# A change to a kernel

A Trainium2 kernel in raw Bass. Each change is traced through the code before it is run; then its result is given, and at the end why.

## The inputs

From the reference program:

~~~python
D_MODEL = 1024
BATCH = 1
SEQ = 256
DEPTH = 2
LRU_WIDTH = D_MODEL // 2
LRU_BLOCKS = 8
LRU_BLOCK = LRU_WIDTH // LRU_BLOCKS
CONV_WIDTH = 4
LRU_C = 8.0
RET_HEADS = 8
RET_DIM = 64
RET_WIDTH = RET_HEADS * RET_DIM
RET_CHUNK = 128
RET_THETA = 10000.0
AB_IN = 2 * LRU_WIDTH + 4 * RET_WIDTH
AB_OUT = LRU_WIDTH + RET_WIDTH
NSA_HEADS = 16
NSA_KV_GROUPS = 4
NSA_HEAD_DIM = 64
NSA_REP = NSA_HEADS // NSA_KV_GROUPS
KV_WIDTH = NSA_KV_GROUPS * NSA_HEAD_DIM
CMP_LEN = 32
CMP_STRIDE = 16
SLC_LEN = 64
SLC_TOPK = 16
WINDOW = 512
NSA_QBLOCK = 32
ROPE_THETA = 500000.0
ROT_DIM = NSA_HEAD_DIM // 4
NSA_IN = NSA_HEADS * NSA_HEAD_DIM + 6 * KV_WIDTH + 3 * NSA_HEADS
FFN_HIDDEN = ((8 * D_MODEL // 3 + 255) // 256) * 256
EPS = 1e-6
NEG = -1e30
BIG = 1e30
N_EVEN = (DEPTH + 1) // 2
N_ODD = DEPTH // 2
GRID_W = 64
CTX_LEN = 256
HEAD_DIM = 64
BRANCH_W = 256
N_BRANCH = 4
A_Q_HEADS = 4
A_KV_HEADS = 2
D_Q_HEADS = 4
D_KV_HEADS = 2
FNET_GROUPS = 4
SGU_GROUPS = 4
GROUP_W = 64
def setup_inputs(seed=0):
    out = dict(first_inputs(seed))
    for name, value in second_inputs(seed + 1).items():
        if name != "x":
            out[name + "_2"] = value
    return out
def setup_inputs(seed=0):
    import zlib
    import numpy as np
    out = dict(_drawn_inputs(seed))
    spreads = {}
    factors = {'attn_norm': 4.966,
     'conv_b': 2.922,
     'gate_a_b': 8.0,
     'gate_x_b': 8.0,
     'cmp_pe_k': 8.0,
     'cmp_pe_v': 32.118,
     'ffn_norm': 5.9,
     'final_norm': 5.69,
     'ctx_2': 4.615,
     'norm_w_2': 8.0,
     'b_ada_2': 3.622,
     'qn_a_2': 8.0,
     'kn_a_2': 8.0,
     'qn_d_2': 8.0,
     'kn_d_2': 8.0,
     'sink_d_2': 8.0,
     'b_sp_2': 8.0,
     'b_merge_2': 8.0}
    for name, (base, spread) in spreads.items():
        noise = np.random.default_rng([zlib.crc32(name.encode()), seed]).standard_normal(out[name].shape)
        drawn = base * np.exp(spread * noise) if base else spread * noise
        out[name] = jnp.asarray(drawn.astype(out[name].dtype))
    for name, factor in factors.items():
        out[name] = (out[name] * factor).astype(out[name].dtype)
    return out
~~~

## The kernel

This version passes the check below. Parts that the changes do not touch are left out, as marked.

~~~python
import numpy as np
import concourse.bass as bass
from concourse import mybir
from contextlib import ExitStack
import itertools
F32 = mybir.dt.float32
F32R = mybir.dt.float32r
BF16 = mybir.dt.bfloat16
ALU = mybir.AluOpType
ACT = mybir.ActivationFunctionType
AX = mybir.AxisListType
EPS = 1e-6
NSLOT = 3
FNET = 28, 31
SLOT = 2048
NSTAGE = 4
ARENA = 18608
HI, LO = 48, 112
SWAPPED = ("hq", "hk", "nks", "nkw", "nq0", "nq1", "nq2", "nq3", "k0", "k1")
# ... lines 20 to 22 left out
class Signal:
    def __init__(self, sem):
        self.sem, self.n, self.value = sem, 0, {}
    def tick(self, name=None):
        self.n += 1
        if name is not None:
            self.value[name] = self.n
        return self.sem, 1
    def mark(self, name):
        self.value[name] = self.n
    def now(self):
        return self.sem, self.n
    def of(self, name):
        return self.sem, self.value[name]
class Counting(Signal):
    def of(self, name):
        return self.sem, self.value.get(name, 1)
class Banks:
# ... lines 41 to 44 left out
        self.next, self.holds, self.turns = 0, [None] * 8, {}
    def take(self, name, n=1, among=None):
# ... lines 47 to 52 left out
        gone = {}
# ... lines 54 to 62 left out
    def emptied(self, name, signal):
        self.empty.setdefault(name, {})[signal.sem] = signal.n
# ... lines 65 to 84 left out
def build(nc, A, out):
    ctx = ExitStack()
    with ctx:
        def sb(name, cols, dt=F32):
            return ctx.enter_context(nc.sbuf_tensor(name, [128, cols], dt))
        def sem(name):
            return ctx.enter_context(nc.semaphore(name))
        PL, PN = _params_layout()
        CL, CN = _consts_layout()
# ... lines 94 to 98 left out
        ring = sb("ring", NSLOT * SLOT)
        par = sb("par", PN)
        con = sb("con", CN)
        sb("before_x", 88)
        X = sb("X", 4096)[:, :].rearrange("p (k n) -> p k n", k=8)
# ... lines 104 to 108 left out
        XH, XL = XX[:, 0], XX[:, 1]
# ... lines 110 to 112 left out
        MOD = sb("MOD", 100)
# ... lines 114 to 124 left out
        s_pe, s_ve, s_ac, s_gp = sem("tensor_did"), sem("vector_did"), sem("scalar_did"), sem("gpsimd_did")
        s_stage = [sem(f"stage_landed{j}") for j in range(NSTAGE)]
        s_hi, s_lo = sem("weight_high"), sem("weight_low")
        s_slot = [sem(f"ring_landed{i}") for i in range(NSLOT)]
        s_const = [sem(f"const_landed{i}") for i in range(6)]
        s_x = [sem(f"x_landed{i}") for i in range(4)]
        s_quarter = [sem(f"quarter_landed{i}") for i in range(4)]
# ... lines 132 to 137 stand in the diff
            return par[:, a:a + n]
        def C(name, i=0, n=None):
            a, m = CL[name]
            return con[:, a + i:a + (m if n is None else i + n)]
        def view(at, cols, shape=None, **dims):
            v = arena[:, at:at + cols]
            return v.rearrange(shape, **dims) if shape else v
        four, two = dict(shape="p (a n) -> p a n", a=4), dict(shape="p (a n) -> p a n", a=2)
        eight = dict(shape="p (a n) -> p a n", a=8)
        ident = C("ident")
        SQ0, SQ1 = view(0, 2048, **eight), view(2048, 2048, **eight)
        SQC = C("decay").rearrange("p (k n) -> p k n", k=8)
        RT = SM[:, 256:512]
        MODS = [MOD[:, 48 * l:48 * l + 48].rearrange("p (m v) -> p m v", v=2) for l in range(2)]
        first, cut = CL["bones2"][0] + 2, CL["decay"][0]
        NOW, CTX = slice(0, 256), slice(256, 512)
# ... lines 154 to 175 left out
        def quarter(j):
            src, raw, hi, lo, _ = half(j // 2)
            return [v[:, j % 2 * 512:j % 2 * 512 + 512] for v in (src, raw, hi, lo)]
        def load(e, m):
            src, raw, _, _, j = half(m)
# ... lines 181 to 185 left out
            e.dma_start(raw, src).then_inc(s_stage[j], 16)
        def high(e, m):
# ... lines 188 to 191 left out
            e.activation(hi, raw, ACT.Copy).then_inc(s_hi, 1)
# ... lines 193 to 205 left out
        class Chunk:
# ... lines 207 to 211 left out
            def arrive(self, e, k):
                m = 2 * self.n + 1 + (k >= self.blocks // 2)
                if m > self.come:
                    self.come = m
                    if m > 2:
# ... lines 217 to 223 stand in the diff
        def ring_load(e, rings, name, src):
            n, i, cols = rings.n, rings.n % NSLOT, src.shape[-1]
            rings.n += 1
            if n >= NSLOT:
                e.wait_ge(*(ve if n - NSLOT in ROWS else pe).of(f"ring{n - NSLOT}"))
            e.dma_start(ring[:, i * SLOT:i * SLOT + cols], src).then_inc(s_slot[i], 16)
        def ring_take(e, rings, cols, shape, **dims):
            while rings.n in ROWS:
                rings.n += 1
            n, i = rings.n, rings.n % NSLOT
            rings.n += 1
            e.wait_ge(s_slot[i], 16 * (n // NSLOT + 1))
            return ring[:, i * SLOT:i * SLOT + cols].rearrange(shape, **dims), n
        def tile(e, name, n=1, among=None):
            ap, gone = banks.take(name, n, among)
            for s, v in gone:
                e.wait_ge(s, v)
            return ap
        def product(e, dst, w, k, cols, xh, xl, start, stop, turned=False):
# ... lines 243 to 251 left out
        def features(e, dst, w, c, name, x=None, xs=NOW, parts=(XH, XL)):
            for k in range(8):
                if x:
                    x(k)
                last = product(e, dst, w, k, slice(c, c + 128), parts[0][:, k, xs], parts[1][:, k, xs], k == 0, k == 7)
            last.then_inc(*pe.tick(name))
        def rows(e, dst, w, t, cols, name, x=None, base=0, parts=(XH, XL)):
            xs = slice(base + t * 128, base + t * 128 + 128)
            for k in range(8):
                if x:
                    x(k)
                last = product(e, dst, w, k, cols, parts[0][:, k, xs], parts[1][:, k, xs], k == 0, k == 7, turned=True)
# ... lines 264 to 330 left out
        def adapted_vector(e, p, src, gain, shift, inv, t, xs, hold=None):
# ... lines 332 to 351 left out
        def run(*work):
            work = list(work)
            while work:
                work = [g for g in work if next(g, g) is not g]
        def meet(e, *names):
            for s, n in zip((pe, ve, ac, gp), names * 4):
                e.wait_ge(*s.of(n))
# ... lines 359 to 390 left out
        def parts_scalar(e, p, src, ready, ks=range(8)):
# ... lines 392 to 458 left out
        def hybrid_tensor(e, flow, rings):
# ... lines 460 to 531 left out
            rms = rms_tensor(e, "hn", H.cat, lambda k: (e.wait_ge(s_const[2], 16), e.wait_ge(*ac.of(f"hn.sq{k}"))))
# ... lines 533 to 694 left out
            e.tensor_tensor(H.cos, C("rcos"), RT, ALU.mult).then_inc(*ve.tick())
# ... lines 696 to 763 left out
        def hybrid_scalar(e, flow):
# ... lines 765 to 807 left out
            for t in range(4):
                e.wait_ge(*ve.of(f"h.xr{t // 2}"))
                e.activation(H.conv[:, t, :], H.xr[:, t, 0:256], ACT.Identity, scale=P("conv_w", t * 4),
                             bias=P("conv_b", t)).then_inc(*ac.tick(f"h.tap{t}"))
# ... lines 812 to 823 left out
            for j in range(2):
                for g, dst, bias in ((0, H.gr, "ga_b"), (1, H.gi, "gx_b")):
                    e.wait_ge(*pe.of(f"h.gate{g}{j}"))
                    for h in range(2):
                        e.activation(dst[:, 2 * j + h, :], banks[f"h.gate{g}{j}"][:, h * 256:(h + 1) * 256], ACT.Sigmoid,
                                     bias=P(bias, 2 * j + h)).then_inc(*ac.tick(f"h.gate{g}{j}"))
# ... lines 830 to 878 left out
        def hybrid_sync(e, flow, rings):
            xT = A["xT"].rearrange("p (k n) -> p k n", k=8)
            ms = list(flow.ahead())
            for j in range(4):
                e.dma_start(X[:, 2 * j:2 * j + 2, NOW], xT[:, 2 * j:2 * j + 2, :]).then_inc(s_x[j], 16)
                src, raw, _, _ = quarter(j)
# ... lines 885 to 898 left out
        def ffn_tensor(e, flow, l, beside):
            p = f"f{l}"
            rms = rms_tensor(e, p, SQ0, lambda k: e.wait_ge(*ac.of(f"{p}.sq{k}")))
# ... lines 902 to 928 left out
        def ffn_vector(e, flow, l, q, beside):
# ... lines 930 to 962 left out
            rows = iter([(t, v) for t in range(9, 14) for v in range(2)] if l == 0 else [])
# ... lines 964 to 966 left out
            for m in range(8):
# ... lines 968 to 974 left out
                e.tensor_tensor(X[:, m, NOW], banks[f"{p}.w2.{m}"][:, 0:256], X[:, m, NOW], ALU.add).then_inc(
# ... lines 976 to 982 left out
        def ffn_scalar(e, flow, l, q, beside):
            p = f"f{l}"
            def high(c):
                e.wait_ge(*ve.of(f"{p}.hh.{c}"))
                for k in (2 * c, 2 * c + 1):
                    e.activation(hidden(k)[:, 0, :], F.hh[c % 3][:, k % 2, :], ACT.Copy).then_inc(*ac.tick(f"{p}.yh{k}"))
            for c in range(11):
# ... lines 990 to 992 left out
                high_next(e, flow)
                if c == 0:
# ... lines 995 to 1013 stand in the diff
                    if m + j == 0:
                        high(10)
# ... lines 1016 to 1019 left out
                else:
# ... lines 1021 to 1023 left out
                    e.activation(SQ1[:, m, :], X[:, m, NOW], ACT.Square, scale=P("final_norm", m)).then_inc(
                        *ac.tick(f"n00.sq{m}"))
                next(beside, None)
            ac.mark(f"{p}.end")
# ... lines 1028 to 1037 stand in the diff
                e.tensor_tensor(F.sg[c % 3], F.sg[c % 3], spread(RT, 2, 256), ALU.mult).then_inc(*gp.tick(f"{p}.gate{c}"))
            for m in range(8):
                next(beside, None)
            gp.mark(f"{p}.end")
# ... lines 1042 to 1048 stand in the diff
                    e.dma_start(X[:, :, CTX], A["ctxT"].rearrange("p (k n) -> p k n", k=8)).then_inc(s_const[5], 16)
        class Unit:
# ... lines 1051 to 1077 left out
        def evenly(N, steps):
            return [-(-(n + 1) * steps // (N + 3)) + -n * steps // (N + 3) for n in range(N + 3)]
        def attend_tensor(e, p, units, S, T, scores, values, beside, steps, last=None, behind=iter(())):
            N, NT = len(units), len(T)
            def turn(n):
                u, s = units[n], probs(S, n, units[n])
                b = tile(e, f"{p}.turn{n}", 2 if u.nj * u.heads > 4 else 1, (4,))
                e.wait_ge(*ve.of(f"{p}.scaled{n}"))
                if u.packed:
                    t = e.transpose(b[0:u.kp, 0:128], s.rearrange("p q h j -> p (q h j)"), ident)
                for jt in range(0 if u.packed else u.nj):
                    for i in range(u.heads):
                        c = (jt * u.heads + i) * 128
                        t = e.transpose(b[0:u.kp, c:c + 128], s[:, i // u.hh, i % u.hh, jt * 128:jt * 128 + u.kp], ident)
                t.then_inc(*pe.tick(f"{p}.turn{n}"))
            scores(0)
            for n in range(N + 3):
                if n + 1 < N:
                    scores(n + 1)
                if n >= 3:
                    values(n - 3, T[(n - 3) % NT])
                for _ in range(steps[n]):
                    next(beside, None)
                if N - 1 <= n <= N and last:
                    last(n - N + 1)
                if 1 <= n <= N:
                    turn(n - 1)
                for _ in range(steps[n]):
                    next(behind, None)
            if last:
                last(2)
            run(beside)
            run(behind)
        def attend_vector(e, p, units, S, T, finish, beside, steps, share):
# ... lines 1112 to 1158 left out
        def turned(e, signal, p, n, u, T, a, z):
# ... lines 1160 to 1162 left out
            dst, src = T[n % len(T)][0:u.kp, a:z], banks[f"{p}.turn{n}"][0:u.kp, a:z]
            if signal is ve:
                e.tensor_copy(dst, src).then_inc(*ve.tick(f"{p}.turned{n}"))
                banks.emptied(f"{p}.turn{n}", ve)
            else:
                e.activation(dst, src, ACT.Copy).then_inc(*ac.tick(f"{p}.turned{n}"))
                banks.emptied(f"{p}.turn{n}", ac)
        def attend_scalar(e, p, units, S, T, beside, steps, share, done=lambda n: None):
            N = len(units)
            def exps(n):
                u, s, v = units[n], probs(S, n, units[n]), scored(p, n, units[n])
                nm, sm, se = [small(n, i, u) for i in range(3)]
                e.wait_ge(*ve.of(f"{p}.max{n}"))
                if n >= 3:
                    e.wait_ge(*pe.of(f"{p}.turn{n - 3}"))
                for q in range(2):
                    for h in range(u.hh):
                        rate = u.rate if isinstance(u.rate, float) else u.rate[:, q, h:h + 1]
                        e.activation(s[:, q, h, :], v[:, q, h, :], ACT.Exp, bias=nm[:, q, h:h + 1], scale=rate,
                                     accum_out=sm[:, q, h:h + 1]).then_inc(*ac.tick(f"{p}.exp{n}"))
                banks.emptied(f"{p}.score{n}", ac)
                if u.sink is not None:
                    e.activation(se, se, ACT.Exp).then_inc(*ac.tick(f"{p}.exp{n}"))
            for n in range(N + 3):
                if n < N:
                    exps(n)
                if n < N:
                    for _ in range(steps[n]):
                        next(beside, None)
                if n >= 3:
                    done(n - 3)
                if 1 <= n <= N:
                    u = units[n - 1]
                    turned(e, ac, p, n - 1, u, T, 0, min(u.turned, 512) if share else u.turned)
                if n >= N:
                    for _ in range(steps[n]):
# ... lines 1199 to 1212 stand in the diff
            if v == 0:
                e.wait_ge(*ac.of(f"m.rows{l}"))
# ... lines 1215 to 1217 left out
            e.scalar_tensor_tensor(out=(M.spent, w)[v], in0=w, scalar=1.0, in1=M.rows[:, v, :], op0=ALU.mult, op1=ALU.mult,
                                   accum_out=MODS[0][:, t, v:v + 1]).then_inc(*ve.tick(f"m.row{t}"))
            if v == 1 and t % 2 == 1:
# ... lines 1221 to 1285 stand in the diff
        N.bufk, N.bufv = [view(5120 + 960 * n, 960, "p (l n) -> p l n", l=16) for n in range(2)]
        N.vs, N.vw = [view(7040 + 512 * n, 512, "p (t c) -> p t c", t=2) for n in range(2)]
        N.ks, N.kw = [view(8064 + 512 * n, 512, **two) for n in range(2)]
        N.gk = view(10112, 60)
        N.kcT, N.kct = [view(10232 + 32 * n, 32, **two) for n in range(2)]
        N.gvp = view(13298, 656)
        N.vcs = view(10322, 512, "p (i d) -> p i d", i=8)
        N.Tc = view(10834, 128)
        N.gt = view(11090, 96, "p (t c) -> p t c", t=2)
        N.pe2 = view(11186, 64)
        N.S = [view(11250 + 1024 * n, 1024) for n in range(3)]
        N.w2 = view(14340, 128, "p (a c) -> p a c", a=2)
# ... lines 1298 to 1305 stand in the diff
        def nsa_value(n):
            it, t2, f, _ = N.at[n]
            return banks[f"n.value{it}{t2}{f}"][:, 0:256].rearrange("p (h n) -> p h n", h=2)
        N.part, N.value = nsa_part, nsa_value
# ... lines 1310 to 1321 left out
        def nsa_tensor(e, flow, rings):
            rms = rms_tensor(e, "nn", SQ0, lambda k: e.wait_ge(*ac.of(f"nn.sq{k}")))
# ... lines 1324 to 1376 left out
                at = 80 * i - 16 * (i % 4)
                t = e.matmul(b[0:64, i * 64:i * 64 + 64], N.gvp[:, at:at + 64], w2[:, 1, :], start=True, stop=True)
# ... lines 1379 to 1388 stand in the diff
                    e.wait_ge(*ve.of("nkc.roped"))
                    e.wait_ge(*gp.of("nkw.roped"))
# ... lines 1391 to 1394 left out
                scores_tensor(e, "n", n, N.units[n], lambda h: N.q[:, t2 * 4 + 2 * f + h, it * 128:it * 128 + 128],
                              (N.kcT, N.ks, N.kw)[br][:, t2, 0:N.units[n].J])
            held = {}
            def values(n, T):
# ... lines 1399 to 1420 left out
            def begin(j, ks):
# ... lines 1422 to 1424 left out
                for k in ks:
                    e.wait_ge(*ve.of(f"n.x{N.last[k // 2]}"))
                    t = product(e, held["b"][:, j * 512:j * 512 + 256], w, k, slice(j * 128, j * 128 + 128), XH[:, k, NOW],
                                XL[:, k, NOW], k == 0, k == 7)
                return t
# ... lines 1430 to 1436 stand in the diff
            held["out"].done()
            residual_tensor(e, flow, "n", "nsa_out", None, 1)
            pe.mark("n.end")
        def nsa_vector(e, flow):
            def blocks():
                e.wait_ge(s_pe2, 48)
                for src, dst, what in ((N.kc, N.bufk, 0), (N.vc, N.bufv, 1)):
                    for g in range(4):
                        r = slice((g % 2) * 64, (g % 2) * 64 + 64)
                        for a in range(2):
                            for lh in range(2):
# ... lines 1448 to 1451 left out
                                e.tensor_tensor(dst[a * 64:a * 64 + 64, lh * 8:lh * 8 + 8, g * 15:g * 15 + 15], sv[:, a],
                                                pv.to_broadcast([64, 8, 15]), ALU.add).then_inc(*ve.tick("n.blocks"))
                                yield
            rms, work = rms_vector(e, "nn"), blocks()
# ... lines 1456 to 1501 left out
            e.wait_ge(*gp.of("n.zero"))
# ... lines 1503 to 1509 left out
            kc = N.kcT[:, :, 0:15]
            e.tensor_tensor(kc, kc, spread(C("ecos"), 2, 15), ALU.mult).then_inc(*ve.tick())
# ... lines 1512 to 1529 stand in the diff
                    e.wait_ge(*ac.of(f"n.xh{n}"))
# ... lines 1531 to 1537 stand in the diff
            e.wait_ge(*pe.of("f0.end"))
            e.dma_start(N.pe2[0:64, :], A["pe"]).then_inc(s_pe2, 16)
            e.dma_start(N.pe2[64:128, :], A["pe"]).then_inc(s_pe2, 16)
            e.dma_start(view(14340, 128), A["cmp_w2"]).then_inc(s_pe2, 16)
# ... lines 1542 to 1567 left out
            e.wait_ge(*gp.of("n.zero"))
# ... lines 1569 to 1572 left out
            sums = banks["n.cv"][0:64, 0:60].rearrange("p (g a n) -> p g a n", g=4, a=1).to_broadcast([64, 4, 2, 15])
            e.activation(N.gvp[0:64, 0:640].rearrange("p (g a c) -> p g a c", g=4, a=2)[:, :, :, 0:15], sums,
                         ACT.Gelu_apprx_tanh).then_inc(*ac.tick("n.cv"))
# ... lines 1576 to 1591 stand in the diff
            rms_gpsimd(e, "nn")
            for v in (N.vcs, N.Tc, N.gk, N.gvp, N.kcT):
                e.wait_ge(*gp.now())
                e.memset(v, 0.0).then_inc(*gp.tick("n.zero"))
# ... lines 1596 to 1600 left out
            gp.mark("n.end")
        def nsa_ahead(e, rings):
# ... lines 1603 to 1611 stand in the diff
                yield
# ... lines 1613 to 1620 stand in the diff
            return lambda k: MODS[l][:, 8 + k, v:v + 1]
        def shift2(l, v):
            return lambda k: MODS[l][:, k, v:v + 1]
        SHIFT = MODS[1][:, 0:8, 0:1].to_broadcast([128, 8, 2])
        def context_tensor(e):
            rms = rms_tensor(e, "n01", SQC, lambda k: e.wait_ge(*ac.of(f"n01.sq{k}")))
# ... lines 1627 to 1630 left out
        def context_vector(e):
# ... lines 1632 to 1639 left out
            work = adapted_vector(e, "n01", X[:, :, CTX], gain2(0, 1), shift2(0, 1), banks["n01.inv"][:, 0:256], SQC, CTX,
# ... lines 1641 to 1644 left out
        def context_scalar(e):
# ... lines 1646 to 1651 left out
            e.wait_ge(*pe.of("f1.up"))
            work = adapted_scalar(e, "n01", shift2(0, 1), SQC, CTX)
# ... lines 1654 to 1689 left out
        def final_vector(e, flow):
            e.tensor_tensor(B.gain, MODS[0][:, 8:16, 0], P("final_norm", 0, 8), ALU.mult).then_inc(*ve.tick("fn.gain"))
# ... lines 1692 to 1696 left out
            e.tensor_scalar(B.m[:, 0:2], b[:, 0:2], EPS, None, ALU.add).then_inc(*ve.tick())
# ... lines 1698 to 1703 left out
            e.tensor_scalar(B.m[:, 2:4], B.u, EPS, None, ALU.add).then_inc(*ve.tick("fn.mean"))
# ... lines 1705 to 1716 left out
            for k in range(8):
                e.scalar_tensor_tensor(out=X[:, k, NOW], in0=X[:, k, NOW], scalar=P("final_norm", k),
                                       in1=banks["fn.inv1"][:, 0:256], op0=ALU.mult, op1=ALU.mult).then_inc(*ve.tick("fn.x"))
            banks.emptied("fn.inv1", ve)
        def final_scalar(e, flow):
            e.wait_ge(*pe.of("fn.sums1"))
# ... lines 1723 to 1729 stand in the diff
            e.tensor_tensor(B.r, B.m, C("mhalf", 0, 4), ALU.pow).then_inc(*gp.tick("fn.pow"))
        WS, WQ = SM[:, 520:524], SM[:, 524:528]
        def late_vector(e, L, br):
# ... lines 1733 to 1741 left out
            e.tensor_scalar(WQ[:, 2 * br:2 * br + 2], WS[:, 2 * br:2 * br + 2], P("qkn", L.l * 4 + br * 2), None,
                            ALU.mult).then_inc(*ve.tick(f"{p}.late"))
        def late_scalar(e, L, br):
            p = f"k{L.l}{br}"
            e.wait_ge(*ve.of(f"{p}.late"))
            for a in range(2):
                q = L.R[br][:, a, 0:256]
                e.activation(L.S3[br][:, a, 0:256], q, ACT.Square, bias=WS[:, 2 * br + a:2 * br + a + 1]).then_inc(
                    *ac.tick(f"{p}.sq"))
                e.wait_ge(*ac.now())
                e.activation(q, q, ACT.Identity, scale=P("qkn", L.l * 4 + br * 2),
                             bias=WQ[:, 2 * br + a:2 * br + a + 1]).then_inc(*ac.tick(f"{p}.raw"))
        def adapted(v):
            return f"n1{v}", shift2(1, v), ((SQ0, view(12288, 2048, **eight))[v], (NOW, CTX)[v])
        def between_vector(e, flow, L):
# ... lines 1757 to 1769 left out
            work = adapted_vector(e, p, X[:, :, CTX], gain2(1, 1), shift, banks["n11.inv"][:, 0:256], t, xs, "n11.inv")
# ... lines 1771 to 1774 left out
        def between_scalar(e, flow, L):
# ... lines 1776 to 1786 left out
            work = adapted_scalar(e, p, shift, t, xs)
# ... lines 1788 to 1840 left out
        MERGED = (0, 3, 2, 1)
# ... lines 1842 to 1861 left out
        def early_tensor(e, flow, L):
            norms = [rms_tensor(e, f"n1{v}", SQM[v], lambda k, v=v: e.wait_ge(*ac.of(f"n1{v}.sq{k}"))) for v in range(2)]
            steps = {(0, 1, 0): norms, (0, 1, 4): norms, (1, 0, 1): norms[:1], (1, 1, 4): norms[1:]}
# ... lines 1865 to 2083 left out
        def outer_tensor(e, flow, L, c, r, beside=None):
# ... lines 2085 to 2320 left out
        def gate_scalar(e, L, n):
# ... lines 2322 to 2326 left out
            e.activation(L.SG[n % 2], banks[f"g{l}.{m}.{i}"][:, 0:L.NT], ACT.Sigmoid,
                         bias=P("b_merge", l * 32 + MERGED[i] * 8 + m)).then_inc(*ac.tick(f"g{l}.{m}.{i}"))
# ... lines 2329 to 2372 left out
        def layer_tensor(e, flow, rings, L):
# ... lines 2374 to 2376 left out
            def scores(n):
# ... lines 2378 to 2383 left out
            def values(n, T):
# ... lines 2385 to 2437 left out
        def layer_vector(e, flow, L):
            l, NT = L.l, L.NT
            e.tensor_scalar(L.nsink, P("sink", l * 4, 4), -1.0, None, ALU.mult).then_inc(*ve.tick())
# ... lines 2441 to 2443 left out
            def finish(n):
# ... lines 2445 to 2455 left out
            for c in range(4):
                for i in range(4):
# ... lines 2458 to 2461 left out
                    for m in (2 * c, 2 * c + 1):
# ... lines 2463 to 2465 left out
                        if i == 0:
                            e.tensor_tensor(L.M[:, m, :], y, s, ALU.mult).then_inc(*ve.tick(f"y{l}.{m}.{i}"))
# ... lines 2468 to 2471 left out
                                e.wait_ge(*gp.of(f"u{l}.{n - 4}"))
                            e.tensor_tensor(u, y, s, ALU.mult).then_inc(*ve.tick(f"y{l}.{m}.{i}"))
# ... lines 2474 to 2479 stand in the diff
                e.tensor_tensor(EX[:, 1, :, 256:258], SHIFT, EX[:, 0, :, 256:258].bitcast(F32), ALU.subtract).then_inc(*ve.tick())
            for c in range(4):
                low_next(e, flow)
                for j in range(2):
                    m = 2 * c + j
                    e.wait_ge(*pe.of(f"o{l}.{m}"))
                    for v in range(NT // 256):
                        xs = slice(v * 256, v * 256 + 256)
                        e.scalar_tensor_tensor(out=X[:, m, xs], in0=banks[f"o{l}.{m}"][:, xs],
                                               scalar=MODS[l][:, 16 + m, v:v + 1], in1=X[:, m, xs], op0=ALU.mult,
                                               op1=ALU.add).then_inc(*ve.tick(f"o{l}.{m}.{v}"))
# ... lines 2491 to 2497 left out
        def layer_scalar(e, flow, L):
# ... lines 2499 to 2506 left out
            for c in range(4):
                for i in range(4):
# ... lines 2509 to 2512 left out
                    for m in (2 * c, 2 * c + 1):
                        if n > 1:
                            gate_scalar(e, L, n)
                        if i == 3:
                            e.wait_ge(*gp.of(f"u{l}.{n}"))
                            e.activation(L.MH[:, m, :], L.M[:, m, :], ACT.Copy).then_inc(*ac.tick(f"M{l}.xh{m}"))
# ... lines 2519 to 2524 stand in the diff
                if l == 0:
                    for m in (2 * c, 2 * c + 1):
                        e.wait_ge(*ve.of(f"o{l}.{m}.0"))
                        e.activation(EX[:, 0, m, 0:256], X[:, m, NOW], ACT.Copy, scale=gain2(1, 0)(m)).then_inc(
# ... lines 2529 to 2534 left out
        def layer_gpsimd(e, L):
# ... lines 2536 to 2546 left out
            for c in range(4):
                for i in range(4):
                    for m in (2 * c, 2 * c + 1):
                        if i > 0:
                            e.wait_ge(*ve.of(f"y{l}.{m}.{i}"))
                            e.wait_ge(*gp.now())
                            e.tensor_tensor(L.M[:, m, :], L.M[:, m, :], L.T2[n % 2], ALU.add).then_inc(*gp.tick(f"u{l}.{n}"))
                        if i == 3 and m % 2 == 0:
# ... lines 2555 to 2560 stand in the diff
            if l == 1:
                e.wait_ge(*pe.of("early"))
            ring_load(e, rings, f"sp_{l}", A[f"sp_{l}"])
# ... lines 2564 to 2571 stand in the diff
            hybrid_tensor(e, flow, rings)
            ffn_tensor(e, flow, 0, iter(()))
# ... lines 2574 to 2620 left out
        banks = Banks(psum)
        pe, ve, ac, gp = [Counting(s) for s in (s_pe, s_ve, s_ac, s_gp)]
# ... lines 2623 to 2625 left out
        pe, ve, ac, gp = [Signal(s) for s in (s_pe, s_ve, s_ac, s_gp)]
        for signal, before in zip((pe, ve, ac, gp), counted):
# ... lines 2628 to 2651 left out
def constants():
    CL, CN = _consts_layout()
# ... lines 2654 to 2697 left out
    end = np.arange(15) * 16 + 31
    vis = end[None, None, :] <= (np.arange(2)[:, None, None] * 128 + i[None, :, None])
    before = np.where(i[None, :] >= i[:, None], 0.0, NEG)
# ... lines 2701 to 2720 left out
def kernel(**inputs):
    import concourse.bacc as _bacc
    from concourse.bass_utils import run_bass_kernel_spmd as _run
    I = {k: np.asarray(v) for k, v in inputs.items()}
    def cols(w, c=256):
        K, N = w.shape
# ... lines 2727 to 2739 left out
    arr = {"xT": tokens(I["x"][0]), "ctxT": tokens(I["ctx_2"][0]), "consts": constants()}
# ... lines 2741 to 2753 left out
    put("b_ada", tiles(I["b_ada_2"]))
    put("norm_w2", tiles(I["norm_w_2"]))
# ... lines 2756 to 2778 left out
    arr["nsa_in"] = cols(w[:, order.ravel()])
    g = np.zeros((1, 128, 8, 256), np.float32)
    g[0, :, :, 0:48] = w[:, 2560:].reshape(8, 128, 48).transpose(1, 0, 2)
    arr["nsa_gates"] = g.reshape(1, 128, 2048)
    arr["nsa_out"] = cols(I["nsa_w_out"][0][qcols])
    arr["pe"] = np.ascontiguousarray(np.concatenate([I["cmp_pe_k"][0].T, I["cmp_pe_v"][0].T], 1))
    arr["cmp_1"] = np.concatenate([I[f"cmp_{n}_w1"][0].reshape(16, 128, 64).transpose(1, 0, 2).reshape(128, 1024)
                                   for n in "kv"], 1)
    arr["cmp_w2"] = np.zeros((128, 128), np.float32)
# ... lines 2788 to 2795 stand in the diff
        w = I["w_in_2"][l]
        order = np.arange(2816)
# ... lines 2798 to 2800 left out
        for h in list(range(0, 8)) + list(range(12, 16)):
            order[h * 64:h * 64 + 64] = order[h * 64:h * 64 + 64][partners(32)]
        arr[f"in_{l}"] = cols(w[:, order])
        arr[f"out_{l}"] = cols(I["w_out_2"][l])
# ... lines 2805 to 2824 left out
    arr = {k: np.ascontiguousarray(v) for k, v in arr.items()}
    A = {k: nc.dram_tensor(k, v.shape, mybir.dt.from_np(v.dtype), kind="ExternalInput").ap() for k, v in arr.items()}
# ... lines 2827 to 2831 left out
~~~

## The check

Each version is built for the chip and then run in the instruction-level simulator with its race detector on. The run must end, and the outputs must be finite and agree with the reference within bounds. A version can fail by a data race, a semaphore race, a deadlock, NaN or inf, wrong values, a read of memory that it has not written, or a refusal by the build. The simulator fills memory that was never written with NaN and refuses most reads of bytes that still belong to an earlier tile. The race detector takes semaphore waits and drains, with what follows from them, as order. Queue order serves between TensorE's matmuls and transposes, except in the row-tile case below; on another engine it does not order a compute instruction's write after an earlier compute instruction's read, whatever the distance. It also counts as data races, when nothing orders them, two engines on one PSUM bank and 32-partition quadrant, reads included; two matmuls from different row tiles of one tiling mode into one bank and quadrant; and two Pool instructions in which different Q7 cores both read or both write the same 16 partitions, the cores being counted from each operand's start partition. A wait on an engine's compute instruction covers its earlier compute instructions. Most reads of SBUF or PSUM bytes last written under another tensor's name are refused, padding included.

## Change 1, to the kernel above

~~~diff
--- before.py
+++ after.py
@@ -132,6 +132,7 @@
         s_pe2 = sem("pe_landed")
         s_out = sem("out_landed")
         s_rows = sem("vector_rows_landed")
+        s_tile = [sem(f"late_tile_landed{i}") for i in range(2)]
         s_swap = {name: sem(f"swapped_{name}") for name in SWAPPED}
         def P(name, i=0, n=1):
             a = PL[name][0] + i
@@ -217,7 +218,7 @@
                         e.wait_ge(s_lo, m - 2)
             def done(self):
                 pe.mark(f"chunk{self.n}")
-        ROWS = list(range(1, 8)) + list(range(21, 26))
+        ROWS = list(range(1, 8)) + list(range(9, 14))
         class Ring:
             def __init__(self):
                 self.n, self.names = 0, []
@@ -995,19 +996,16 @@
                     inverse_scalar(e, p)
                     if l == 0:
                         meet(e, *["h.end"] * 4)
-                        rows_load(e)
+                        rows_load(e, M.rows)
                     else:
-                        rows_silu(e, l)
+                        rows_silu(e, l, M.rows)
                 e.wait_ge(*ve.of(f"{p}.up.{c}"))
                 e.activation(F.sg[c % 3], F.sg[c % 3], ACT.Silu).then_inc(*ac.tick(f"{p}.silu{c}"))
                 if l + c == 0:
-                    rows_silu(e, l)
+                    rows_silu(e, l, M.rows)
                 if l + c == 0:
                     e.activation(identM, ident, ACT.Copy).then_inc(*ac.tick())
                     e.activation(MK[:, 128:416], C("masks"), ACT.Copy).then_inc(*ac.tick("masks"))
-                    e.wait_ge(*gp.of("m.zero"))
-                    e.activation(M.c[:, :, 0:2], P("cvec", 0, 16).rearrange("p (k v) -> p k v", v=2), ACT.Silu).then_inc(
-                        *ac.tick("m.c"))
             for m in range(8):
                 for j, _ in enumerate(down_chunks(m)):
                     high_next(e, flow)
@@ -1028,10 +1026,6 @@
         def ffn_gpsimd(e, l, beside):
             p = f"f{l}"
             rms_gpsimd(e, p)
-            if l == 0:
-                e.wait_ge(*ve.of("h.end"))
-                e.wait_ge(*gp.now())
-                e.memset(M.c, 0.0).then_inc(*gp.tick("m.zero"))
             for c in range(11):
                 e.wait_ge(*ac.of(f"{p}.silu{c}"))
                 e.wait_ge(*gp.now())
@@ -1042,7 +1036,7 @@
         def ffn_sync(e, flow, l, ahead):
             for c in range(22 + 11):
                 load_next(e, flow)
-                if c in ((0, 1, 2, 9, 13, 17, 21, 27, 30), (0, 1, 2, 9, 13))[l]:
+                if c in ((0, 1, 2, 9, 13, 17, 21, 27), (0, 1, 2, 9, 13))[l]:
                     next(ahead)
                 if l == 0 and c == 8:
                     e.wait_ge(*ve.of("h.end"))
@@ -1199,14 +1193,14 @@
                         next(beside, None)
             run(beside)
         M = Box()
-        M.c = C("decay", 0, 256).rearrange("p (k v) -> p k v", v=32)
-        M.buf = [C("decay", 256 + 256 * n, 256) for n in range(2)]
-        M.rows, M.spent = view(2048, 2048, **two), C("decay", 768, 1024)
-        def rows_load(e):
-            e.dma_start(M.rows, A["cvecs"].rearrange("p (v n) -> p v n", v=2)).then_inc(s_rows, 16)
-        def rows_silu(e, l):
+        M.rows, M.spent = view(2048, 2048, **two), C("decay", 0, 1024)
+        M.late, M.gone = view(14336, 2048, **two), con[:, CL["rcos"][0]:CL["rcos"][0] + 1024]
+        M.tile = [view(16384 + 1024 * n, 1024) for n in range(2)]
+        def rows_load(e, dst):
+            e.dma_start(dst, A["cvecs"].rearrange("p (v n) -> p v n", v=2)).then_inc(s_rows, 16)
+        def rows_silu(e, l, dst):
             e.wait_ge(s_rows, 16 + 16 * l)
-            e.activation(M.rows, M.rows, ACT.Silu).then_inc(*ac.tick(f"m.rows{l}"))
+            e.activation(dst, dst, ACT.Silu).then_inc(*ac.tick(f"m.rows{l}"))
         def modulation_row(e, l, t, v):
             n = ROWS[t // 2]
             w = ring[:, n % NSLOT * SLOT + t % 2 * 1024:n % NSLOT * SLOT + t % 2 * 1024 + 1024]
@@ -1221,65 +1215,31 @@
                 ve.mark(f"ring{n}")
             if v == 1 and t == 23:
                 modulation_ends(e, 0)
+        def late_load(e, t):
+            if t >= 2:
+                e.wait_ge(*ve.of(f"m.late{t - 2}"))
+            e.dma_start(M.tile[t % 2], A["ada_1"][t]).then_inc(s_tile[t % 2], 16)
+        def modulation_late(e, t):
+            w = M.tile[t % 2]
+            e.wait_ge(*ac.of("m.rows2"))
+            e.wait_ge(s_tile[t % 2], 16 * (t // 2 + 1))
+            if 0 < t < 16:
+                e.wait_ge(*ve.of(f"m.late{t - 1}"))
+            for v in range(2) if t < 16 else (0,):
+                e.scalar_tensor_tensor(out=M.gone if t < 16 and v == 0 else w, in0=w, scalar=1.0, in1=M.late[:, v, :], op0=ALU.mult,
+                                       op1=ALU.mult, accum_out=MODS[1][:, t, v:v + 1]).then_inc(*ve.tick(f"m.late{t}"))
+            if t == 23:
+                modulation_ends(e, 1)
         def modulation_ends(e, l):
             bias, nw = [v.rearrange("p (m a) -> p m a", a=1).to_broadcast([128, n, 2])
-                        for v, n in ((P("b_ada", 24 * l, 24), 24), (P("norm_w2", 8 * l, 8), 8))]
+                        for v, n in ((P("b_ada", 24 * l, 16), 16), (P("norm_w2", 8 * l, 8), 8))]
             e.wait_ge(*ve.now())
-            e.tensor_tensor(MODS[l], MODS[l], bias, ALU.add).then_inc(*ve.tick())
+            for v in range(2 - l):
+                e.tensor_tensor(MODS[l][:, 16:24, v], MODS[l][:, 16:24, v], P("b_ada", 24 * l + 16, 8), ALU.add).then_inc(*ve.tick())
+            e.tensor_tensor(MODS[l][:, 0:16, :], MODS[l][:, 0:16, :], bias, ALU.add).then_inc(*ve.tick())
             e.wait_ge(*ve.now())
             e.scalar_tensor_tensor(out=MODS[l][:, 8:16, :], in0=MODS[l][:, 8:16, :], scalar=1.0, in1=nw, op0=ALU.add,
                                    op1=ALU.mult).then_inc(*ve.tick(f"m.{l}"))
-        def modulation_tensor(e, rings):
-            for c in range(12):
-                w, n = ring_take(e, rings, 2048, "p (g k c) -> p g k c", g=4, k=2)
-                if c % 4 == 0:
-                    b = tile(e, f"m.{c // 4}", 1, (7,))
-                if c == 0:
-                    e.wait_ge(*ac.of("m.c"))
-                for k in range(2):
-                    for g in range(4):
-                        t = e.matmul(b[32 * g:32 * g + 32, 0:256], M.c[:, c % 4 * 2 + k, :], w[:, g, k, :],
-                                     start=c % 4 + k == 0, stop=c % 4 + k == 4)
-                t.then_inc(*pe.tick(f"m.{c // 4}"))
-                pe.mark(f"ring{n}")
-                yield
-        def modulation_turns(e):
-            for c in range(12):
-                if c % 4 == 3:
-                    u = c // 4
-                    b = tile(e, f"m.v{u}", 1, (7,))
-                    e.wait_ge(*ac.of(f"m.{u}"))
-                    for j in range(2):
-                        t = e.transpose(b[:, 128 * j:128 * j + 128], M.buf[u % 2][:, j * 128:(j + 1) * 128], ident)
-                    t.then_inc(*pe.tick(f"m.v{u}"))
-                yield
-        def modulation_vector(e):
-            for c in range(12):
-                if c % 4 == 3:
-                    u = c // 4
-                    m = u * 8
-                    to = MODS[1][:, m:m + 8, :].rearrange("p (g j) v -> p j g v", j=2)
-                    bias = P("b_ada", 24 + m, 8).rearrange("p (g j a) -> p j g a", j=2, a=1).to_broadcast([128, 2, 4, 2])
-                    e.wait_ge(*pe.of(f"m.v{u}"))
-                    e.tensor_tensor(to, banks[f"m.v{u}"][:, 0:256].rearrange("p (j g v) -> p j g v", j=2, g=4)[:, :, :, 0:2],
-                                    bias, ALU.add).then_inc(*ve.tick())
-                    banks.emptied(f"m.v{u}", ve)
-                    if u == 2:
-                        nw = P("norm_w2", 8, 8).rearrange("p (m a) -> p m a", a=1).to_broadcast([128, 8, 2])
-                        e.wait_ge(*ve.now())
-                        e.scalar_tensor_tensor(out=MODS[1][:, 8:16, :], in0=MODS[1][:, 8:16, :], scalar=1.0, in1=nw,
-                                               op0=ALU.add, op1=ALU.mult).then_inc(*ve.tick("m.1"))
-                yield
-        def modulation_scalar(e):
-            for c in range(12):
-                if c % 4 == 3:
-                    u = c // 4
-                    e.wait_ge(*pe.of(f"m.{u}"))
-                    if u > 1:
-                        e.wait_ge(*pe.of(f"m.v{u - 2}"))
-                    e.activation(M.buf[u % 2], banks[f"m.{u}"][:, 0:256], ACT.Copy).then_inc(*ac.tick(f"m.{u}"))
-                    banks.emptied(f"m.{u}", ac)
-                yield
         N = Box()
         N.q, N.tmp = view(0, 2048, **eight), view(2048, 2048, **eight)
         N.kc, N.vc = [view(4096 + 512 * n, 512, **two) for n in range(2)]
@@ -1298,8 +1258,7 @@
         N.T = [N.Tc] + [view(4096 + 1024 * n, 1024) for n in range(2)]
         N.units, N.at = [], []
         N.last = (14, 17, 20, 23)
-        N.steps = [1, 1, 1] + evenly(21, 7)
-        N.later = [n + (i in (2, 4)) for i, n in enumerate(N.steps)]
+        N.steps = [int(n in (2, 4)) for n in range(27)]
         def nsa_part(v, n):
             it, t2, f, _ = N.at[n]
             return v[:, 4 * t2 + 2 * f:4 * t2 + 2 * f + 2, it * 128:it * 128 + 128]
@@ -1379,10 +1338,6 @@
             t.then_inc(*pe.tick("n.vcs"))
             e.wait_ge(*ve.of("n.kcT"))
             rope_tensor(e, "nkc", N.kcT[:, :, 0:15], 2, C("p8"), n=15)
-            beside, turns = modulation_tensor(e, rings), modulation_turns(e)
-            for _ in range(2):
-                next(beside)
-                next(turns)
             def scores(n):
                 it, t2, f, br = N.at[n]
                 if n == 0:
@@ -1430,7 +1385,7 @@
             def last(i):
                 for j, ks in (((0, (0, 1, 2, 3)),), ((1, (0, 1, 2, 3)),), ((0, (4, 5)), (1, (4, 5))))[i]:
                     begin(j, ks)
-            attend_tensor(e, "n", N.units, N.S, N.T, scores, values, beside, N.steps, last, turns)
+            attend_tensor(e, "n", N.units, N.S, N.T, scores, values, iter(()), N.steps, last)
             for j in range(2):
                 t = begin(j, range(6, 8))
             t.then_inc(*pe.tick("n.begun"))
@@ -1512,18 +1467,10 @@
             e.wait_ge(*ve.now())
             e.tensor_tensor(kc, kc, N.kct[:, :, 0:15], ALU.add).then_inc(*ve.tick("nkc.roped"))
             e.wait_ge(*ac.of("n.gates"))
-            def later(work):
+            def later():
                 for c in (2, 3):
-                    for _ in range(2):
-                        next(work)
-                        yield
                     rope(c)
                     yield
-                yield from work
-            beside = modulation_vector(e)
-            for _ in range(2):
-                next(beside)
-            beside = later(beside)
             def finish(n):
                 it, t2, f, br = N.at[n]
                 if br == 2:
@@ -1531,7 +1478,7 @@
                     e.tensor_tensor(N.part(XL, n), N.value(n), N.part(XH, n).bitcast(F32), ALU.subtract).then_inc(
                         *ve.tick(f"n.x{n}"))
                     banks.emptied(f"n.value{it}{t2}{f}", ve)
-            attend_vector(e, "n", N.units, N.S, N.T, finish, beside, N.later, True)
+            attend_vector(e, "n", N.units, N.S, N.T, finish, later(), N.steps, True)
             residual_vector(e, flow, "n", "f1", "n.begun")
             ve.mark("n.end")
         def nsa_scalar(e, flow):
@@ -1576,16 +1523,13 @@
             banks.emptied("n.cv", ac)
             exchange("n.q2", N.q[:, 4:6, :], 4)
             exchange("n.q3", N.q[:, 6:8, :], 6)
-            beside = modulation_scalar(e)
-            for _ in range(2):
-                next(beside)
             def done(n):
                 if N.at[n][3] == 2:
                     e.wait_ge(*pe.of(f"n.value{n}"))
                     e.activation(N.part(XH, n), N.value(n), ACT.Copy).then_inc(*ac.tick(f"n.xh{n}"))
-            attend_scalar(e, "n", N.units, N.S, N.T, beside, N.steps, True, done)
+            attend_scalar(e, "n", N.units, N.S, N.T, iter(()), N.steps, True, done)
             e.wait_ge(*gp.of("n.end"))
-            rows_load(e)
+            rows_load(e, M.rows)
             residual_scalar(e, flow, "n", "f1", ((ve, 23),))
             ac.mark("n.end")
         def nsa_gpsimd(e):
@@ -1603,9 +1547,8 @@
             for j in range(7):
                 ring_load(e, rings, f"rows{j}", A["ada_0"][j])
                 yield
-            for name, src in (("cmp_1", A["cmp_1"]), ("ada0", A["ada_1"][0])):
-                ring_load(e, rings, name, src)
-                yield
+            ring_load(e, rings, "cmp_1", A["cmp_1"])
+            yield
         def final_ahead(e, rings):
             for j in range(7, 12):
                 ring_load(e, rings, f"rows{j}", A["ada_0"][j])
@@ -1613,8 +1556,6 @@
         def nsa_sync(e, flow, rings):
             for c in range(11):
                 load_next(e, flow)
-            for c in range(1, 12):
-                ring_load(e, rings, f"ada{c}", A["ada_1"][c])
             for c in range(4):
                 load_next(e, flow)
         def gain2(l, v):
@@ -1723,7 +1664,10 @@
             e.activation(B.wide[1], banks["fn.sums1"][:, 0:256], ACT.Copy).then_inc(*ac.tick("fn.part1"))
             banks.emptied("fn.sums1", ac)
             high_next(e, flow)
+            meet(e, *["f1.end"] * 4)
+            rows_load(e, M.late)
             run(adapted_scalar(e, "n00", shift2(0, 0), SQ0, NOW))
+            rows_silu(e, 2, M.late)
         def final_gpsimd(e):
             e.wait_ge(*ve.of("fn.mean"))
             e.wait_ge(*gp.now())
@@ -2474,6 +2418,8 @@
                         banks.emptied(f"y{l}.{m}.{i}", ve)
                         if i == 3 and m % 2:
                             merged_low(e, ve, L, m)
+                        if l == 0 and n < 24:
+                            modulation_late(e, n)
                         n += 1
             if l == 0:
                 e.wait_ge(*ac.of("early.shift"))
@@ -2519,6 +2465,7 @@
                         n += 1
             if l == 0:
                 e.wait_ge(*pe.of("l0.merged"))
+                e.wait_ge(*ve.of("m.1"))
                 e.activation(EX[:, 0, :, 256:258], SHIFT, ACT.Copy).then_inc(*ac.tick("early.shift"))
             for c in range(4):
                 high_next(e, flow)
@@ -2555,6 +2502,7 @@
                             merged_low(e, gp, L, m)
                         n += 1
             gp.mark(f"l{l}.end")
+        LATER = [5 * p // 4 + 2 for p in range(11)]
         def layer_sync(e, flow, rings, l):
             for c in range(8 + 2):
                 load_next(e, flow)
@@ -2564,8 +2512,14 @@
             ring_load(e, rings, f"bsp_{l}", A[f"bsp_{l}"])
             load_next(e, flow)
             ring_load(e, rings, f"fnet_{l}", A[f"fnet_{l}"])
+            if l == 0:
+                late_load(e, 0)
+                late_load(e, 1)
             for c in range(20 + 4):
                 load_next(e, flow)
+                if l == 0 and c in LATER:
+                    for j in range(2):
+                        late_load(e, 2 * LATER.index(c) + 2 + j)
         def tensor(e):
             flow, rings = Stream(), Ring()
             banks.restart()
@@ -2788,8 +2742,7 @@
     arr["cmp_w2"][0:64, 0:64] = I["cmp_k_w2"][0][:, partners(16)]
     arr["cmp_w2"][0:64, 64:128] = I["cmp_v_w2"][0]
     arr["ada_0"] = np.ascontiguousarray(I["w_ada_2"][0].T.reshape(12, 2, 128, 1024).transpose(0, 2, 1, 3)).reshape(12, 128, 2048)
-    arr["ada_1"] = np.ascontiguousarray(I["w_ada_2"][1].reshape(4, 2, 128, 3, 4, 256).transpose(3, 0, 2, 4, 1, 5)).reshape(
-        12, 128, 2048)
+    arr["ada_1"] = np.ascontiguousarray(I["w_ada_2"][1].T).reshape(24, 128, 1024)
     arr["cvecs"] = np.ascontiguousarray(np.broadcast_to(np.concatenate([I["c_2"][0], I["c_ctx_2"]])[None], (128, 2048)))
     hd = np.concatenate([np.arange(h * 64, h * 64 + 64) for h in (0, 2, 1, 3)])
     for l in range(2):
~~~

### Trace

1. The diff, in order.
   - `s_tile`: two new semaphores.
   - `ROWS`: the second run moves from 21..25 to 9..13.
   - `ffn_scalar`: `rows_load` and `rows_silu` take a destination; the `M.c` work goes.
   - `ffn_gpsimd`: the `M.c` memset goes.
   - `ffn_sync`: nine `next(ahead)` calls become eight for layer 0.
   - `M`: `M.c` and `M.buf` go. `M.spent` moves to decay 0..1023, `M.late` is arena 14336..16383, `M.gone` is 1024 columns of `con` from rcos, and `M.tile` is arena 16384..18431.
   - New `late_load` and `modulation_late`; `modulation_ends` is split; the four `modulation_*` generators go.
   - NSA loses its modulation beside work, and `N.steps` is rewritten.
   - `nsa_ahead` and `nsa_sync` lose the ada ring loads.
   - `final_scalar` loads and activates `M.late`.
   - The layer 0 loops call `modulation_late`, wait `m.1`, and call `late_load`.
   - `ada_1` becomes 24 tiles of [128, 1024].

2. Ring numbering. Previously cmp_1 was load 8, ada0..ada11 were 9..20, and rows7..rows11 were 21..25. Twelve loads go, so the rows become 9..13, which is the new `ROWS`. Load 9 waits for `ring6` on the vector signal and load 11 for `ring8` on the tensor signal. The tensor `ring_take` skips 1..7, takes 8, then skips 9..13 to reach 14. The counts agree.

3. `ahead`. `nsa_ahead` yields seven rows and then cmp_1, eight in all. The layer 0 tuple now holds 0, 1, 2, 9, 13, 17, 21, 27, eight entries, so no StopIteration arises.

4. `s_rows`. There are three loads: `M.rows` in f0, `M.rows` at the end of NSA, and `M.late` in final. The waits are 16, 32 and 16 + 16·2 = 48. The third load is issued after `meet(e, *["f1.end"] * 4)`, well past the second wait. Each wait needs all the increments issued up to it, so none can be met by a different set.

5. Tile loads and their semaphores. `late_load(0)` and `late_load(1)` carry no tile wait. `late_load(t)` for t ≥ 2 waits `m.late{t-2}`. The consumer waits `16 * (t // 2 + 1)` on `s_tile[t % 2]`: t = 0 gives 16, t = 2 gives 32, t = 23 gives 192 after twelve loads on slot 1. Load t starts only after the vector has used t−2, whose own wait was met, so one transfer at a time is in flight per semaphore.

6. Can sync stand still? `LATER` is 2, 3, 4, 5, 7, 8, 9, 10, 12, 13, 14. At entry p, tiles 2p+2 and 2p+3 are loaded, which covers 2..23. Sync then waits for `m.late{2p}` and `m.late{2p+1}`, issued in gate group p. If each outer c uses one outer chunk and four gate chunks, group p needs chunk 5(p//4) + 1 + p%4: 1 for p = 0, 6 for p = 4, 13 for p = 10. Sync has then loaded chunks through 2, 7 and 14, one further. The lookahead lines are left out; a lookahead of one chunk does not block.

7. Values in `MODS[1]`. For t < 16 both v are accumulated; for t ≥ 16 only v = 0. `modulation_ends(e, 1)` adds bias to rows 16..23 for v = 0 only, then to 0..15 for both. Column v = 1 of rows 16..23 would be read in the residual only if layer 1 spans more than 256 columns; the definition of `L.NT` is left out. The reader `SHIFT` on the scalar engine comes after the new `e.wait_ge(*ve.of("m.1"))`, and the vector's reading of it comes after `early.shift`. Those reads are ordered.

8. Space and legality. `M.tile` ends at 18432, below `ARENA` 18608. All operands of the new instructions are float32 in SBUF on all 128 partitions, and the accumulator output has the form `modulation_row` already uses. Which constants lie in the 1024 columns from rcos, and which layer 0 buffers lie above 14336, stand in lines left out.

9. Order inside `modulation_late`, trip t = 0. The waits are `m.rows2` and `s_tile[0]` ≥ 16; `0 < t < 16` is false. Instruction v = 0 is `scalar_tensor_tensor(out=M.gone, in0=w, in1=M.late[:, 0, :])`, reading `w` = arena 16384..17407. Instruction v = 1 has `out=w, in0=w`, writing the same 1024 columns. Is the write of v = 1 ordered after the read of v = 0? The loop body is the instruction alone: `for v in range(2) if t < 16 else (0,):` then the call with `.then_inc(*ve.tick(f"m.late{t}"))`. No `wait_ge` stands between the two.

10. Trips t = 1 and t = 15. The wait is `ve.of(f"m.late{t - 1}")`, the last tick of the tile before. It orders the rewrite of `M.gone`, but it comes before v = 0 of the current tile. The pair on `w` is again without a wait, sixteen times in all. For t ≥ 16 there is a single instruction, which reads and writes `w` itself, so no pair exists.

11. Does queue order close it? The check states that on an engine other than TensorE queue order does not order a write after an earlier read. The Trainium skill's VectorE page says that the drain between vector instructions is a start-to-start gap and not a data-visibility fence, and that an instruction which is not held starts earlier. All operands here start at partition 0, so nothing shown holds v = 1. The kernel treats the same shape with care elsewhere: in `late_scalar` the Square reads `q`, then `e.wait_ge(*ac.now())` stands before the Identity that writes `q`. In `modulation_row`, which also ends with `out=(M.spent, w)[v]`, three lines before the instruction are left out, so its guard cannot be seen. In `modulation_late` every line is printed. The suspicion stays open.

12. Remaining neighbours. The next `late_load` into the slot waits for the v = 1 tick, which covers v = 0 as well, so the transfer is ordered. `modulation_ends` begins with a wait on `ve.now()`, which covers all accumulator writes.

13. Weighing. Ring numbers, row semaphores, tile counts and the `m.1` readers close. A stall in sync depends on an unseen lookahead, and clobbered constants on an unseen layout. The unordered pair on `M.tile` is on printed lines and occurs on every schedule, first at t = 0 of layer 0. The forecast is a data race on the vector engine between the v = 0 read and the v = 1 write of the tile.

Verdict before the run: it fails with a data race (chance of passing: 17 in 100).

### Result

The version deadlocked.

~~~text
DeadlockException: Deadlock detected!
simulate(): machine quiescent with 27 timeline(s) still parked — deadlock:
  core 0 I-12340: parked on SemWait { wait: SyncWait { sync_type: semaphore, id: 111, ant_name: Some("ring_landed1"), wait_mode: sem_ge_imm, wait_value: Some(160), wait_reg: None }, receive_overhead_ns: 7 }
  core 0 I-14755: parked on SemWait { wait: SyncWait { sync_type: semaphore, id: 100, ant_name: Some("tensor_did"), wait_mode: sem_ge_imm, wait_value: Some(347), wait_reg: None }, receive_overhead_ns: 4 }
  core 0 I-15765: parked on SemWait { wait: SyncWait { sync_type: semaphore, id: 100, ant_name: Some("tensor_did"), wait_mode: sem_ge_imm, wait_value: Some(392), wait_reg: None }, receive_overhead_ns: 8 }
  core 0 I-16446: parked on SemWait { wait: SyncWait { sync_type: semaphore, id: 109, ant_name: Some("weight_low"), wait_mode: sem_ge_imm, wait_value: Some(215), wait_reg: None }, receive_overhead_ns: 0 }
  core 0 I-6737: parked on SemWait { wait: SyncWait { sync_type: semaphore, id: 101, ant_name: Some("vector_did"), wait_mode: sem_ge_imm, wait_value: Some(613), wait_reg: None }, receive_overhead_ns: 29 }
[cut]
~~~

## Trying a fix

The message, cut after five waits, has one wait on `ring_landed1` for 160. With `NSLOT` 3 and `16 * (n // NSLOT + 1)`, slot 1 and 160 mean load 28, the first number of `FNET = 28, 31`. Removing twelve ada loads put fnet_0 and fnet_1 at 16 and 19, as sp_0 follows the rows at 14. Twenty loads in all give slot 1 seven arrivals, 112, so 160 never comes; the other waits likely follow. `ROWS` was renumbered and `FNET` forgotten. The repair must name 16 and 19, which keep slot 1 and wait for 96 and 112; restoring loads would undo the change. Separately, steps 9 to 11 rightly find v = 1 of `modulation_late` overwriting the tile that v = 0 reads, with no wait between them; the second hunk adds one.

~~~diff
--- before.py
+++ after.py
@@ -12,5 +12,5 @@
 EPS = 1e-6
 NSLOT = 3
-FNET = 28, 31
+FNET = 16, 19
 SLOT = 2048
 NSTAGE = 4
@@ -1227,4 +1227,6 @@
                 e.wait_ge(*ve.of(f"m.late{t - 1}"))
             for v in range(2) if t < 16 else (0,):
+                if v:
+                    e.wait_ge(*ve.now())
                 e.scalar_tensor_tensor(out=M.gone if t < 16 and v == 0 else w, in0=w, scalar=1.0, in1=M.late[:, v, :], op0=ALU.mult,
                                        op1=ALU.mult, accum_out=MODS[1][:, t, v:v + 1]).then_inc(*ve.tick(f"m.late{t}"))
~~~

Load 16 is the sixth on slot 1 and load 19 the seventh, so waits for 96 and 112 can be met. The added wait counts only the vector tick just issued, so it cannot stand still, and it orders the tile's read before its rewrite. Risk remains in what the deadlock hid: the first two tile loads carry no wait of their own, and the arena and constant layouts are unseen. The lookahead of sync is another. A pass is somewhat likelier than not. Chance of passing: 66 in 100.

The patched version passed the check.

The pass confirms `FNET = 16, 19`; it cures the deadlock and gives up no part of the change. The second hunk's wait adds order between two tile instructions. The check's rule is that queue order on this engine does not order a write after an earlier read. "Counts only the vector tick just issued" is false: `ve.now()` holds every tick so far. That the waits built from `FNET` use the `ring_take` formula rests on left-out lines. The patched version was not run on a chip.

## Why change 1 failed

The rule is in the code: a wait above the sum of all increments that its semaphore can receive never ends. Before the change the fnet loads really were 28 and 31, so the constant agreed with the ring.

A chip would hang too; the Trainium skill's page on debugging hangs lists unsatisfiable semaphore waits as a cause. Not run on a chip.

The trace in hindsight. Step 2 went wrong. It followed the numbering only as far as "skips 9..13 to reach 14" and closed with "The counts agree", as if `ROWS` were the only constant tied to ring numbers. `FNET` near the top was never visited. Step 13 repeats the error when it lists the ring numbers among the points that close.

Step 13 also forecast the pair in steps 9 to 11 as the fault that the run would report, and the run reported a deadlock. By the check's rule the pair does lack order, so steps 9 to 11 hold. No run shown reports that race, and the patched version has a wait between the two instructions, so its pass is no test of the pair. Whether a chip would go wrong there is not settled.

Step 13's suspicion that sync might stall on lookahead is not what happened: the patched version keeps `LATER` unchanged and ends.

To carry over. When a change adds, removes or reorders loads in a numbered ring, list every constant that holds a ring number, including unchanged ones outside the diff. Recompute each wait from the new number of its load, and check it against the total of increments that its slot can receive.
